# A change to a kernel

A Trainium2 kernel in Tile. Each change is traced through the code before it is run; then its result is given, and at the end why.

## The inputs

From the reference program:

~~~python
D_MODEL = 1024
BATCH = 1
SEQ = 512
DEPTH = 2
CHUNK = 64
EPS = 1e-6
ROPE_BASE = 10000.0
RET_HEADS = 4
RET_DIM = 128
RET_VDIM = 128
ATT_HEADS = 8
ATT_DIM = 64
ATT_LEFT_CHUNKS = 8
REL_CLIP = 128
REL_SIZE = CHUNK - 1 + REL_CLIP + 1
SB_HEADS = 16
SB_DIM = 64
SB_BLOCK = 128
N_EXPERTS = 16
N_GROUPS = 4
TOP_K = 2
D_EXPERT = 512
N_EVEN = (DEPTH + 1) // 2
N_ODD = DEPTH // 2
RET_W = RET_HEADS * RET_DIM
RET_VW = RET_HEADS * RET_VDIM
ATT_W = ATT_HEADS * ATT_DIM
EVEN_IN = 2 * RET_W + 2 * RET_VW + 3 * ATT_W
EVEN_MIX = RET_VW + ATT_W
EVEN_SPLITS = (RET_W, 2 * RET_W, 2 * RET_W + RET_VW, 2 * RET_W + 2 * RET_VW,
               2 * RET_W + 2 * RET_VW + ATT_W, 2 * RET_W + 2 * RET_VW + 2 * ATT_W)
SB_W = SB_HEADS * SB_DIM
ODD_IN = 3 * SB_W
kernel_name = "hybrid_retention_chunkattn_stickbreaking_grouped_moe"
_drawn_inputs = setup_inputs
def setup_inputs(seed: int = 0) -> dict:
    key = jax.random.key(seed)
    ks = jax.random.split(key, 20)
    def nrm(k, shape, s):
        return jax.random.normal(k, shape, jnp.float32) * s
    return {
        "x": nrm(ks[0], (BATCH, SEQ, D_MODEL), 1.0),
        "c": nrm(ks[1], (BATCH, D_MODEL), 1.0),
        "ada_w": nrm(ks[2], (DEPTH, D_MODEL, 6 * D_MODEL), 0.5 * D_MODEL ** -0.5),
        "ada_b": nrm(ks[3], (DEPTH, 6 * D_MODEL), 0.02),
        "norm1_g": 1.0 + nrm(ks[4], (DEPTH, D_MODEL), 0.02),
        "norm2_g": 1.0 + nrm(ks[5], (DEPTH, D_MODEL), 0.02),
        "even_w_in": nrm(ks[6], (N_EVEN, D_MODEL, EVEN_IN), D_MODEL ** -0.5),
        "even_w_out": nrm(ks[7], (N_EVEN, EVEN_MIX, D_MODEL), EVEN_MIX ** -0.5),
        "att_q_norm_g": 1.0 + nrm(ks[8], (N_EVEN, ATT_DIM), 0.02),
        "att_k_norm_g": 1.0 + nrm(ks[9], (N_EVEN, ATT_DIM), 0.02),
        "att_rel_bias": nrm(ks[10], (N_EVEN, ATT_HEADS, REL_SIZE), 0.2),
        "odd_w_in": nrm(ks[11], (N_ODD, D_MODEL, ODD_IN), D_MODEL ** -0.5),
        "odd_w_out": nrm(ks[12], (N_ODD, SB_W, D_MODEL), SB_W ** -0.5),
        "router_w": nrm(ks[13], (D_MODEL, N_EXPERTS), D_MODEL ** -0.5),
        "router_b": nrm(ks[14], (N_EXPERTS,), 0.01),
        "exp_w_gate": nrm(ks[15], (DEPTH, N_EXPERTS, D_MODEL, D_EXPERT), D_MODEL ** -0.5),
        "exp_w_up": nrm(ks[16], (DEPTH, N_EXPERTS, D_MODEL, D_EXPERT), D_MODEL ** -0.5),
        "exp_w_down": nrm(ks[17], (DEPTH, N_EXPERTS, D_EXPERT, D_MODEL), D_EXPERT ** -0.5),
    }
def setup_inputs(seed=0):
    import zlib
    import numpy as np
    out = dict(_drawn_inputs(seed))
    spreads = {}
    factors = {'norm1_g': 2.99, 'att_q_norm_g': 8.0, 'att_k_norm_g': 6.861, 'att_rel_bias': 4.237}
    for name, (base, spread) in spreads.items():
        noise = np.random.default_rng([zlib.crc32(name.encode()), seed]).standard_normal(out[name].shape)
        drawn = base * np.exp(spread * noise) if base else spread * noise
        out[name] = __import__('jax').numpy.asarray(drawn.astype(out[name].dtype))
    for name, factor in factors.items():
        out[name] = (out[name] * factor).astype(out[name].dtype)
    return out
~~~

## The kernel

This version passes the check below. Parts that the changes do not touch are left out, as marked.

~~~python
import numpy as np
import concourse.bass as bass
import concourse.bacc as bacc
import concourse.tile as tile
from concourse import mybir
from concourse.bass_utils import run_bass_kernel_spmd
from concourse.masks import make_identity
F32 = mybir.dt.float32
F32R = mybir.dt.float32r
BF = mybir.dt.bfloat16
I32 = mybir.dt.int32
AF = mybir.ActivationFunctionType
ALU = mybir.AluOpType
AX = mybir.AxisListType
# ... lines 15 to 18 left out
NK = 8
NE = 16
# ... lines 21 to 23 left out
NX = 7
NS = 3
NU = 3
LP = NE - NS - 1
NL = 2 + NX
PP = True
NQ = (slice(0, 2), slice(2, 3), slice(3, 4))
OB = 2
# ... lines 32 to 38 stand in the diff
HU = (3,)
XG = 2
BA = ((), ())
MA = 1
MB = 1
XA = ((0,), ())
RG = {1: (0, 1), 3: (2, 3)}
# ... lines 46 to 48 left out
UM = 10
HB = 3
FO = (False, False)
ADV = ((0, 1), (0, 2), (1, 0), (1, 1), (1, 2))
FA = (0, 0, 4, 4)
FE = (0.5, 0.5)
FP = 0
QE = ("A", "A", "A")
HD = 2
# ... lines 58 to 64 stand in the diff
        self.tc, self.nc, self.a, self.taps = tc, tc.nc, a, taps or {}
        self.n = 0
        self.jobs = iter(())
    def nm(self, s):
        self.n += 1
        return f"{s}_{self.n}"
    def tap(self, name, dst, src):
        if name in self.taps:
            self.nc.sync.dma_start(dst(self.taps[name]), src)
    def rsqrt(self, pool, ssum, n, N, tag, more=None):
# ... lines 75 to 77 left out
        if more is None:
            nc.vector.tensor_scalar(m, ssum, N * EPS, None, ALU.add)
        else:
            nc.vector.scalar_tensor_tensor(m, ssum, N * EPS, more, ALU.add, ALU.add)
        nc.vector.tensor_scalar(y, m.bitcast(I32), -0.5, float(0x5F3759DF + ((N.bit_length() - 1) << 22)), ALU.mult, ALU.add)
        nc.vector.tensor_scalar(hh, m, -0.5 / N, None, ALU.mult)
        yf = y.bitcast(F32)
        for _ in range(3):
# ... lines 86 to 94 left out
    def split(self, raw, pool=None, tags=("wh", "wl")):
# ... lines 96 to 98 left out
        nc.vector.tensor_tensor(l, raw, h.bitcast(F32), ALU.subtract)
        return h, l
    def wload(self, src, pool=None, tag="w", t=None):
        if t is None:
            t = (pool or self.ring).tile([128, 1024], F32, tag=tag, name=self.nm("w"))
        sh = src.shape
        dst = t
        if len(sh) == 3:
            dst = t.rearrange("p (k n) -> p k n", k=sh[1])
        self.nc.sync.dma_start(dst, src)
        return t
    def ada_bias(self, v):
        t = self.adap.tile([128, 512], F32, tag="adab", name=self.nm("adab"))
        (self.nc.sync if QA else self.nc.gpsimd).dma_start(t, v[:, None, :].to_broadcast([4, 32, 512]))
        return t
    def ada_first(self, l, qt):
        nc, a = self.nc, self.a
        if qt == 0:
            self.A1[l], self.B1[l] = (self.cst.tile([128, 8], F32, name=f"{n}{l}") for n in ("sc", "sh"))
# ... lines 118 to 132 left out
        sh, sc = self.B1[l][:, ks], self.A1[l][:, ks]
        nc.vector.tensor_tensor(sc, v[:, 1], bT[:, 1], ALU.add)
        nc.vector.scalar_tensor_tensor(sc, sc, 1.0, self.n1g[:, l, ks], ALU.add, ALU.mult)
        nc.vector.tensor_tensor(sh, v[:, 0], bT[:, 0], ALU.add)
    def ada_jobs(self, l, q, dve=False):
# ... lines 138 to 177 left out
        sh = self.cst.tile([128, 2, 4], F32, name=f"sh{l}{q}")
# ... lines 179 to 234 left out
    def proj(self, hT, w, col, mode, pre=(), fill=True, korder=(0, 1, 2, 3)):
        nc = self.nc
        ps = [self.mm.tile([128, 512], F32, tag="mm", name=self.nm("mm")) for _ in range(4)]
        for n, kp in enumerate(korder):
            raw = pre[kp] if kp < len(pre) else self.pslab(w, col, kp)
            wh, wl = self.split(raw)
            for kk in range(2):
                k = kp * 2 + kk
                first, last = n + kk == 0, n == 3 and kk == 1
# ... lines 244 to 254 left out
    def even(self, xsrc):
# ... lines 256 to 264 left out
        self.jobs = self.all_jobs()
# ... lines 266 to 298 left out
        for p in range(4):
            pTs, hs = [], []
            for hh in range(2):
# ... lines 302 to 304 left out
                hs.append((bt, self.sp.tile([128, 1280], F32, tag="s", name=self.nm("s")),
# ... lines 306 to 419 left out
    def outproj(self, l, mix, w, xsrc, dst, korder):
# ... lines 421 to 442 left out
        self.early = [self.u1.tile([128, 1024], F32, tag="u1", name=self.nm("we")) for _ in range(EU)]
# ... lines 444 to 447 left out
        def add(t, ps, half):
# ... lines 449 to 458 left out
            xt = self.xap.tile([128, 4, 128], F32, tag="xt", name=self.nm("xt"), bufs=2)
# ... lines 460 to 470 left out
        W = []
# ... lines 472 to 516 left out
        self.yt, self.g2, self.xg = xs[2], xs[3], xs[0:XG]
# ... lines 518 to 532 left out
    def odd(self, xsrc):
# ... lines 534 to 537 left out
        self.jobs = self.all_jobs()
        mix = []
        off = [0, 129, 386, 771]
        W = 1284
# ... lines 542 to 613 left out
    def gate(self, ts, lp, r, lb):
        nc, sm, n, t0 = self.nc, self.gt, len(ts), ts[0]
        T = lambda shape, tag, dt=F32, **k: sm.tile(shape, dt, tag=tag, name=self.nm(tag), **k)
        if t0 == 0:
            X = lambda shape, tag, dt=F32: self.xt.tile(shape, dt, tag=tag, name=self.nm(tag))
# ... lines 619 to 621 left out
        G = self.g
# ... lines 623 to 630 left out
        sh = [128, n * 4, 4, 4]
# ... lines 632 to 634 left out
        nc.vector.tensor_tensor(gt, vj, vi, ALU.is_gt)
        nc.vector.tensor_tensor(eq, eq, self.low[:, None, :, :].to_broadcast(sh), ALU.mult)
        nc.vector.tensor_tensor(gt, gt, eq, ALU.add)
        rank, is2 = T([128, n * 4, 4], "rank"), T([128, n * 4, 4], "is2")
        nc.vector.tensor_reduce(rank, gt, AX.X, ALU.add)
        nc.vector.scalar_tensor_tensor(is2, rank, 1.5, sel, ALU.is_lt, ALU.mult)
        gs, gm, gm2, fb = T([128, n, 4], "gs"), T([128, n], "gm"), T([128, n], "gm2"), T([128, n, 4], "fb")
        nc.vector.tensor_reduce(gs.rearrange("p t g -> p (t g)"), is2, AX.X, ALU.add)
        nc.vector.tensor_reduce(gm, gs, AX.X, ALU.max)
        if n == 1:
            nc.vector.scalar_tensor_tensor(gs[:, 0], gs[:, 0], gm, self.first, ALU.is_equal, ALU.mult)
            nc.vector.tensor_reduce(gm2, gs, AX.X, ALU.max)
            nc.vector.tensor_scalar(fb[:, 0], gs[:, 0], gm2, None, ALU.is_equal)
        else:
            nc.vector.tensor_tensor(gs, gs, gm[:, :, None].to_broadcast([128, n, 4]), ALU.is_equal)
            nc.vector.tensor_tensor(gs, gs, self.first[:, None, :].to_broadcast([128, n, 4]), ALU.mult)
            nc.vector.tensor_reduce(gm2, gs, AX.X, ALU.max)
            nc.vector.tensor_tensor(fb, gs, gm2[:, :, None].to_broadcast([128, n, 4]), ALU.is_equal)
        rk3 = rank.rearrange("p (t g) j -> p t g j", t=n)
        for i in range(n):
            fbb = fb[:, i, :, None].to_broadcast([128, 4, 4])
            for k in range(2):
                nc.vector.scalar_tensor_tensor(C[:, i, k].rearrange("p (g j) -> p g j", g=4), rk3[:, i], float(k), fbb,
                                               ALU.is_equal, ALU.mult)
# ... lines 659 to 665 left out
        tmp, hi = T(s4, "tmp"), T([128, n, 2], "hi")
        nc.vector.tensor_tensor(tmp, C, self.io128[:, None, None, 0:16].to_broadcast(s4), ALU.mult)
        nc.vector.tensor_reduce(hi, tmp, AX.X, ALU.add)
        tmp2, w, rs = T(s4, "tmp2"), G["w"][:, tr], T([128, n], "rs")
        nc.vector.tensor_tensor(tmp2, C, sc[:, :, None, :].to_broadcast(s4), ALU.mult)
        nc.vector.tensor_reduce(w, tmp2, AX.X, ALU.add)
        nc.vector.tensor_tensor(rs, w[:, :, 0], w[:, :, 1], ALU.add)
        nc.vector.reciprocal(rs, rs)
        nc.vector.tensor_tensor(w, w, rs[:, :, None].to_broadcast([128, n, 2]), ALU.mult)
        mk, R = T([128, n, 2, NE], "mk"), T([128, n, 2, 2, NE], "R")
        nc.vector.tensor_tensor(mk, self.io128[:, None, None, 0:NE].to_broadcast([128, n, 2, NE]),
                                hi[:, :, :, None].to_broadcast([128, n, 2, NE]), ALU.is_equal)
        nc.vector.tensor_tensor(R[:, :, :, 0], mk, self.tok1[:, tr, None, None].to_broadcast([128, n, 2, NE]), ALU.mult)
        nc.vector.tensor_tensor(R[:, :, :, 1], mk, w[:, :, :, None].to_broadcast([128, n, 2, NE]), ALU.mult)
        tmp3, lo = T(s4, "tmp3"), T([128, n, 2], "lo")
        nc.vector.tensor_tensor(tmp3, C, pp[:, :, None, :].to_broadcast(s4), ALU.mult)
        nc.vector.tensor_reduce(lo, tmp3, AX.X, ALU.add)
        pi = self.aux.tile([128, 2, NE], F32, tag="aux", name=self.nm("inv"))
        for t in ts:
            for k in range(2):
                oh = T([128, 128], "oh", bufs=OB)
                nc.vector.tensor_scalar(oh, self.io128, lo[:, t - t0, k:k + 1], None, ALU.is_equal)
# ... lines 688 to 694 left out
    def gate_idx(self):
        return self.indices(self.g["sl"], NE, "", self.gt)
    def indices(self, sl, n, sfx, pool, gidx=None):
# ... lines 698 to 700 left out
        f1 = pool.tile([128, n], F32, tag="f1", name=self.nm("f1"))
        if gidx is None:
            gidx = self.rt.tile([128, n], I32, tag="gidx" + sfx, name=self.nm("gidx"))
        nc.vector.tensor_scalar(z, tk, 0.5, None, ALU.is_lt)
        nc.vector.scalar_tensor_tensor(f1, z, 4096.0, tk, ALU.mult, ALU.add)
        self.last_dve = nc.vector.tensor_scalar(gidx, f1, -1.0, None, ALU.add)
        return gidx, sl
    def counts(self, l):
        nc, sm, G = self.nc, self.xt, self.g
        T = lambda shape, tag, dt=F32: sm.tile(shape, dt, tag=tag, name=self.nm(tag))
        R = lambda shape, tag, dt: self.rt.tile(shape, dt, tag=tag, name=self.nm(tag))
        pc = self.logp.tile([128, 16], F32, tag="log", name=self.nm("cnt"))
        for t in range(NT):
            nc.tensor.matmul(pc, self.ones, G["Cb"][:, t, :], start=(t == 0), stop=(t == 3))
# ... lines 715 to 746 stand in the diff
        nc.vector.tensor_tensor(Pm, pe[:, None, NS:].to_broadcast(sh), self.io128[:, 0:M, None].to_broadcast(sh), ALU.is_equal)
        nc.vector.tensor_tensor(big[0:1, 0], Pm[0:1], self.io128[0:1, None, NS:NE].to_broadcast([1, M, M]), ALU.mult)
        nc.vector.tensor_reduce(pf, big[0:1, 0], AX.X, ALU.add)
        nc.vector.tensor_copy(self.perm, pf)
        (nc.gpsimd if PP else nc.vector).tensor_tensor(big, Pm[:, None, :, :].to_broadcast(s4),
# ... lines 752 to 758 stand in the diff
        ex, cum, xo, own = (T([128, 16], i) for i in ("ex", "cum", "xo", "own"))
        nc.vector.tensor_scalar(ex, n_e, 128.5, None, ALU.is_gt)
        nc.vector.scalar_tensor_tensor(ex, n_e, 256.5, ex, ALU.is_gt, ALU.add)
        nc.vector.scalar_tensor_tensor(ex, n_e, 384.5, ex, ALU.is_gt, ALU.add)
        nc.vector.tensor_scalar(own, pe, LP - 2.0, 32.0, ALU.is_equal, ALU.mult)
        nc.vector.tensor_tensor(own, own, n_e, ALU.add)
        nc.vector.tensor_scalar(own, own, 192.5, None, ALU.is_lt)
        nc.vector.scalar_tensor_tensor(own, pe, LP - NU + 0.5, own, ALU.is_gt, ALU.mult)
        nc.vector.scalar_tensor_tensor(own, pe, float(LP), own, ALU.is_equal, ALU.max)
        nc.vector.tensor_tensor(ex, ex, own, ALU.subtract)
        nc.vector.tensor_scalar(ex, ex, 0.0, None, ALU.max)
# ... lines 770 to 783 stand in the diff
        nc.vector.scalar_tensor_tensor(qq, pos, 383.5, qq, ALU.is_gt, ALU.add)
        nc.vector.tensor_tensor(qa, qq, xo[:, None, :].to_broadcast([128, 4, 16]), ALU.add)
        z, d, li, up = T([128, 4, 16], "z2"), T([128, 4, 16], "d2"), T([128, 16], "li"), T([128, 16], "up")
        nc.vector.tensor_scalar(li, pe, -1.0 - LP, -2.0, ALU.add, ALU.max)
        nc.vector.tensor_scalar(up, pe, LP - 2.0, 64.0, ALU.is_equal, ALU.mult)
        s3 = [128, 4, 16]
        nc.vector.scalar_tensor_tensor(z, qq, 1.0, own[:, None, :].to_broadcast(s3), ALU.is_equal, ALU.mult)
        nc.vector.tensor_tensor(d, li[:, None, :].to_broadcast(s3), qa, ALU.subtract)
        nc.vector.tensor_tensor(d, d, z, ALU.mult)
        nc.vector.tensor_tensor(qa, qa, d, ALU.add)
        nc.vector.tensor_tensor(z, z, up[:, None, :].to_broadcast(s3), ALU.mult)
        nc.vector.scalar_tensor_tensor(qa, qq, 0.5, qa, ALU.is_gt, ALU.mult)
        lo = T([128, 4, 16], "xlo")
        nc.vector.scalar_tensor_tensor(lo, qq, -128.0, pos, ALU.mult, ALU.add)
        nc.vector.tensor_tensor(lo, lo, z, ALU.add)
        tmp, v = T([128, 4, 2, 16], "xtmp"), T([128, 2, 4, 2], "xv")
        for i, src in ((0, qa), (1, lo)):
            nc.vector.tensor_tensor(tmp, G["C"], src[:, :, None, :].to_broadcast([128, 4, 2, 16]), ALU.mult)
            nc.vector.tensor_reduce(v[:, i], tmp, AX.X, ALU.add)
        px = self.logp.tile([128, 2 * NL], F32, tag="log", name=self.nm("xinv"))
        R = T([128, 4, 2, 2, NL], "xR")
        for t in range(NT):
            yield
            for k in range(2):
                for i, val in ((0, self.tok1[:, t:t + 1]), (1, G["w"][:, t, k:k + 1])):
                    nc.vector.tensor_scalar(R[:, t, k, i], self.lists, v[:, 0, t, k:k + 1], val,
                                            ALU.is_equal, ALU.mult)
                oh = sm.tile([128, 128], F32, tag="oh", name=self.nm("oh"), bufs=2)
                nc.vector.tensor_scalar(oh, self.io128, v[:, 1, t, k:k + 1], None, ALU.is_equal)
                nc.tensor.matmul(px, oh, R[:, t, k].rearrange("p a n -> p (a n)"), start=(t + k == 0),
                                 stop=(t == 3 and k == 1))
# ... lines 815 to 820 stand in the diff
        order = []
        for r, tg, n in rings:
            order += [(r, tg)] * n
        wi, si = [0], [0]
        def spool():
            si[0] += 1
            return self.wsp2 if si[0] % (HB + HD) >= HB else self.wsp
        def slab(src, t=None):
            if t is not None:
                return self.wload(src, t=t)
            r, tg = order[wi[0] % len(order)]
            wi[0] += 1
            t = early[tg].pop(0) if early.get(tg) else r.tile([128, 1024], F32, tag=tg, name=self.nm("w"))
            return self.wload(src, t=t)
        def load(e, dyn=False, tiles=(None,) * 8, part=2, sel=range(8)):
            es = bass.ds(e, 1) if dyn else slice(e, e + 1)
            gu = [a[w][l, es].rearrange("a k p n -> p (a k) n") for w in ("w_gate", "w_up")]
            dn = a["w_down"][l, es].rearrange("a f n -> (a f) n")
            GU, Dn = [], []
            if part != 1:
                GU = [slab(gu[i % 2][:, i // 2, :], t) for i, t in zip(sel, tiles)]
            if part != 0:
                Dn = [slab(dn[f * 128:(f + 1) * 128, :], tiles[f]) for f in range(4)]
            return GU[0::2], GU[1::2], Dn
        def col(c):
            tabs, i = (base, c) if c < NS else (self.placed, c - NS) if c < NE else ((self.ovt[2], self.ovt[1]), c - NE)
            return tabs[0][:, i:i + 1], tabs[1][:, 1, i:i + 1]
        def gather(c, X, n=128):
            nc.gpsimd.indirect_dma_start(out=X[0:n], out_offset=None, in_=self.hbuf[0:S, :],
                                         in_offset=bass.IndirectOffsetOnAxis(ap=col(c)[0][0:n], axis=0),
                                         bounds_check=S - 1, oob_is_err=False)
            return X
        early = dict(u1=self.early, u=[self.u.tile([128, 1024], F32, tag="u", name=self.nm("we")) for _ in range(UM - 3)])
        fix = [self.u.tile([128, 2, 4, 128], F32R, tag="u", name=self.nm("fix")) for _ in range(3)]
        fewT = m.tile([128, 16, 64], F32, tag="fewT", name=self.nm("fewT"), bufs=1)
        def turn(src, n, tag, tiles, raw):
            full = {}
            for g in range(n // 4):
# ... lines 859 to 870 left out
                nc.vector.tensor_tensor(H[:, 1, a:b], pt[:, a:b], H[:, 0, a:b].bitcast(F32), ALU.subtract)
            return tiles, full
        def xT(X, mode=BA):
            return turn(X, 8, "xT", fix[0:2], [2 * kp + i for kp in mode[0] for i in range(2)])
        def act(c, pg, pu, he=None):
            if he is None:
                he = m.tile([128, 512], F32, tag="he", name=self.nm("he"), bufs=1)
            nc.scalar.activation(he, pg, AF.Silu)
            nc.vector.scalar_tensor_tensor(he, pu, col(c)[1], he, ALU.mult, ALU.mult)
            return he
        def scatter(y, idx):
            nc.gpsimd.indirect_dma_start(out=dst[:, :], out_offset=bass.IndirectOffsetOnAxis(ap=idx, axis=0),
                                         in_=y, in_offset=None, bounds_check=S - 1, oob_is_err=False, compute_op=ALU.add)
        def finish(c, pd, y=None):
            y = self.yt if y is None else y
            for h in range(2):
                s = slice(h * 512, (h + 1) * 512)
                nc.vector.tensor_tensor(y[:, s], pd[h], self.g2[:, s], ALU.mult)
            scatter(y, col(c)[0])
        def bank(tag="mm"):
            return self.mm.tile([128, 512], F32, tag="mm", name=self.nm("mo"))
        def stageA(c, XT, G, U, mid=None, more=None, he=None):
            XT, full = XT
            pg, pu = bank(), bank()
            t = None
            for kp in range(4):
                if kp == MA and mid:
                    t = mid()
                if 2 * kp not in full:
                    gh, gl = self.split(G[kp], spool())
                    uh, ul = self.split(U[kp], spool())
                if more and kp == 0:
                    more.turn()
                for kk in range(2):
                    k = kp * 2 + kk
                    s = slice(kk * 512, (kk + 1) * 512)
                    st, sp = (k == 0), (k == NK - 1)
                    if k in full:
                        nc.tensor.matmul(pg, full[k], G[kp][:, s], start=st, stop=sp)
                        nc.tensor.matmul(pu, full[k], U[kp][:, s], start=st, stop=sp)
                        continue
                    xh, xl = XT[k // 4][:, 0, k % 4, :], XT[k // 4][:, 1, k % 4, :]
                    nc.tensor.matmul(pg, xh, gh[:, s], start=st, stop=False)
                    nc.tensor.matmul(pg, xh, gl[:, s], start=False, stop=False)
                    nc.tensor.matmul(pu, xh, uh[:, s], start=st, stop=False)
                    nc.tensor.matmul(pu, xh, ul[:, s], start=False, stop=False)
                    nc.tensor.matmul(pg, xl, gh[:, s], start=False, stop=sp)
                    nc.tensor.matmul(pu, xl, uh[:, s], start=False, stop=sp)
                    if more:
                        more.a(k, (gh[:, s], gl[:, s]), (uh[:, s], ul[:, s]))
            he = act(c, pg, pu, he)
            if more:
                more.act()
            return he, t
        def heT(he, mode=BA, f=2):
            return turn(he, 4, "heT", fix[f:f + 1], mode[1])
        def stageB(c, ht, Dn, mid=None, at=MB, more=None, yo=None):
            (t,), full = ht
            pd = [bank(), bank()]
            r, parts = None, []
            for f in range(4):
                if f == at and mid:
                    r = mid()
                st, sp = f == 0, f == 3
                if f in full:
                    tri = ((full[f], Dn[f]),)
                else:
                    dh, dl = self.split(Dn[f], spool())
                    tri = ((t[:, 0, f], dh), (t[:, 0, f], dl), (t[:, 1, f], dh))
                for i, (x, y) in enumerate(tri):
                    for h in range(2):
                        nc.tensor.matmul(pd[h], x, y[:, h * 512:(h + 1) * 512], start=(st and i == 0),
                                         stop=(sp and i == len(tri) - 1))
                if more:
                    parts.append((f, dh, dl))
            finish(c, pd, yo)
            if more:
                more.b(parts)
                more.end()
            return r
        def slot(dt=F32, shape=(128, 1024)):
            r, tg = order[wi[0] % len(order)]
# ... lines 953 to 964 stand in the diff
                for k in range(m):
                    nc.tensor.transpose(pt[:, k, :], src[:, k * 128:(k + 1) * 128], self.ident[u.o, u.o])
                nc.scalar.copy(dst, pt)
            def turn(u):
                u.turned(u.X, 8, u.xt)
            def turn2(u):
                u.turned(u.he, 4, u.ht)
            def beside(u, ps, x, ys, st, sp):
                w, k = 8 * u.n, 64 // u.n
                for i, r in enumerate(u.at):
                    nc.tensor.matmul(ps[r, 0:w], x, ys[i // k][:, (i % k) * w:(i % k + 1) * w], start=st, stop=sp,
                                     tile_position=(0, r.start))
            def a(u, G, U, mid=None):
                ps, t = bank(), None
                for kp in range(4):
                    if kp == MA and mid:
                        t = mid()
                    for kk in range(2):
                        k, s = kp * 2 + kk, slice(kk * 512, (kk + 1) * 512)
                        u.beside(ps, u.xt[:, k], (U[kp][:, s], G[kp][:, s]), k == 0, k == NK - 1)
                w, h = 8 * u.n, len(u.at) // 2
                for i in range(h):
                    s = slice(i * w, (i + 1) * w)
                    nc.scalar.activation(u.he[:, s], ps[u.at[h + i], 0:w], AF.Silu)
                    nc.vector.scalar_tensor_tensor(u.he[:, s], ps[u.at[i], 0:w], u.w[u.o], u.he[:, s], ALU.mult, ALU.mult)
                return t
            def b(u, Dn, mid=None):
                pd, t = bank(), None
                for f in range(4):
                    if f == MB and mid:
                        t = mid()
                    u.beside(pd, u.ht[:, f], (Dn[f][:, 0:512], Dn[f][:, 512:1024]), f == 0, f == 3)
# ... lines 997 to 1004 stand in the diff
                u.c, u.X, u.he = c, X, X[:, 0:512]
                u.xt = xt
            def turn(u):
                turn(u.X, 8, "xT", u.xt, [])
            def banks(u):
                u.p = [self.logp.tile([128, 512], F32, tag="log", name=self.nm("uo")),
                       self.aux.tile([128, 512], F32, tag="aux", name=self.nm("uo"))]
            def a(u, k, g, up):
                if k == 0:
                    u.banks()
                for i, (x, j) in enumerate(((0, 0), (0, 1), (1, 0))):
                    for p, y in zip(u.p, (g[j], up[j])):
                        nc.tensor.matmul(p, u.xt[k // 4][:, x, k % 4, :], y, start=(k == 0 and i == 0),
                                         stop=(k == NK - 1 and i == 2))
            def act(u):
                act(u.c, *u.p, u.he)
            def turn2(u):
                u.ht = u.xt[0]
                turn(u.he, 4, "heT", [u.ht], [])
            def b(u, parts):
                u.banks()
                for q in range(2):
                    for f, dh, dl in parts:
                        for i, (x, y) in enumerate(((0, dh), (0, dl), (1, dh))):
                            nc.tensor.matmul(u.p[q], u.ht[:, x, f, :], y[:, q * 512:(q + 1) * 512],
                                             start=(f == 0 and i == 0), stop=(f == 3 and i == 2))
            def end(u):
                finish(u.c, u.p, u.X)
        def get(p, c, n=128):
            return gather(c, self.xg[p % XG], n)
        X0, X1 = get(0, 0), get(1, 1)
        W, held = {}, []
        for e in range(3):
            W[e] = load(e, part=0, sel=range(min(8, HO - wi[0])))[:2]
            held += [x for y in zip(*W[e]) for x in y] + W[e][0][len(W[e][1]):]
            if e == 1:
                D0 = load(0, part=1)[2]
# ... lines 1042 to 1055 stand in the diff
            ti, lv, more = [0], v % 10 // 2, v % 2
            seq = [0, 1, 2] + [NS + r for r in PL[lv]]
            at = {c: p for p, c in enumerate(seq)}
# ... lines 1059 to 1073 stand in the diff
                Ws[p] = load(*which(p), nxt(8), 0)[:2]
            jobs = {}
# ... lines 1076 to 1082 stand in the diff
                    return None
                if p in few:
                    job(p).turn()
                    return None
                return xT(Xs[p])
            def turnH(p):
                if p in few:
                    job(p).turn2()
                    return None
                r = heT(he, BA, 2 if p < NE - 1 else 1)
# ... lines 1093 to 1095 left out
            def A(p, XT, mid):
                un = units.get(p)
                if p in few:
                    return job(p).a(*Ws[p], mid)
                full = un if isinstance(un, Full) else None
                _, t = stageA(seq[p], XT, *Ws[p], mid, full, he)
# ... lines 1102 to 1105 left out
            def B(p, ht, mid):
                if p in few:
# ... lines 1108 to 1110 left out
                y = self.xg[(p - 1) % XG] if p == NE - 1 else None
                r = stageB(seq[p], ht, Ds[p], mid, MB, full, y)
                if un and not full:
                    un.b(Ds[p])
                return r
            A(0, turnX(0), None)
            self.places()
            XT = turnX(1)
# ... lines 1119 to 1125 stand in the diff
                if e + 1 < NE:
                    h = A(e + 1, XT, lambda: turnH(e))
                    Ds[e + 1] = load(*which(e + 1), nxt(4), 1)[2]
                if e + 3 < NE:
                    loadW(e + 3)
                if e == 0:
                    nc.sync.dma_start(self.g2, g2.partition_broadcast(128))
# ... lines 1133 to 1138 stand in the diff
                    units[at[NE - 1]] = Full(NE, xtra[0], sp)
                    units[at[NE - 2]] = Few(64, NE + 1, xtra[1], 0)
                    units[at[NE - 3]] = Few(32, NE + 1, xtra[1], 64, idx=self.ovt[3])
                if e < NE - 2:
                    XT = B(e, h, lambda: turnX(e + 2))
                elif e == NE - 2:
# ... lines 1145 to 1184 stand in the diff
    N = Net(tc, a, taps)
    with ExitStack() as es:
        P = lambda name, bufs, **k: es.enter_context(tc.tile_pool(name=name, bufs=bufs, **k))
        N.cst = cst = P("cst", 1)
        N.sm = P("sm", 2)
        N.rt = P("rt", 1)
        N.ring = P("ring", RW)
        N.u = P("um", UM)
        N.u1 = P("u1", 8)
        dram = P("dram", 1, space=bass.MemoryType.DRAM)
        N.mod = mod = dram.tile([2, 6144], F32, name="mod")
        xbuf = dram.tile([S, D], F32, name="xbuf")
        N.hbuf = dram.tile([S, D], F32, name="hbuf")
        out = a["out"]
        N.ident = cst.tile([128, 128], F32, name="ident")
        make_identity(nc, N.ident)
        c = cst.tile([128, 8], F32, name="c")
        nc.sync.dma_start(c, a["c"])
        N.cs = cs = cst.tile([128, 8], F32, name="cs")
        N.ones32 = cst.tile([128, 32], F32, name="ones32")
        nc.gpsimd.memset(N.ones32, 1.0)
        nc.scalar.activation(cs, c, AF.Silu)
        N.crep = cst.tile([128, 8, 32], F32, name="crep")
        nc.vector.tensor_copy(N.crep, cs[:, :, None].to_broadcast([128, 8, 32]))
        N.n1g = cst.tile([128, 2, 8], F32, name="n1g")
        nc.gpsimd.dma_start(N.n1g, a["n1g"])
        N.n2g = cst.tile([128, 2, 8], F32, name="n2g")
        nc.gpsimd.dma_start(N.n2g, a["n2gT"])
        N.bT = cst.tile([128, 16], F32, name="bT")
        nc.gpsimd.dma_start(N.bT, a["ada_bT"])
        N.qkg = cst.tile([128, 2], F32, name="qkg")
        nc.gpsimd.dma_start(N.qkg, a["qkg"])
        nc.vector.tensor_scalar(N.qkg[:, 0:1], N.qkg[:, 0:1], 0.125, None, ALU.mult)
        N.rw = cst.tile([128, 8, 16], F32, name="rw")
        nc.gpsimd.dma_start(N.rw, a["router_w"].rearrange("(k p) e -> p k e", p=128))
        N.rb = cst.tile([128, 16], F32, name="rb")
        nc.gpsimd.dma_start(N.rb, a["router_b"].partition_broadcast(128))
        N.io128 = cst.tile([128, 128], F32, name="io128")
        nc.gpsimd.iota(N.io128, [[1, 128]], base=0, channel_multiplier=0, allow_small_or_imprecise_dtypes=True)
        N.tok1 = cst.tile([128, 4], F32, name="tok1")
        nc.gpsimd.iota(N.tok1, [[128, 4]], base=1, channel_multiplier=1, allow_small_or_imprecise_dtypes=True)
        N.zero16 = cst.tile([128, 16], F32, name="zero16")
        nc.gpsimd.memset(N.zero16, 0.0)
        N.ties = cst.tile([128, NE - NS], F32, name="ties")
        nc.gpsimd.iota(N.ties, [[1, NE - NS]], base=0, channel_multiplier=0, allow_small_or_imprecise_dtypes=True)
        nc.vector.tensor_scalar(N.ties, N.ties, 1.0 / 32, None, ALU.mult)
        N.lists = cst.tile([128, NL], F32, name="lists")
# ... lines 1232 to 1239 stand in the diff
        N.low = cst.tile([128, 4, 4], F32, name="low")
        nc.gpsimd.memset(N.low, 0.0)
        for i in range(1, 4):
            nc.gpsimd.memset(N.low[:, i, 0:i], 1.0)
        N.ones = cst.tile([128, 128], BF, name="ones")
        nc.gpsimd.memset(N.ones, 1.0)
        N.tri = cst.tile([128, 128], BF, name="tri")
        nc.gpsimd.affine_select(N.tri, N.ones, [[1, 128]], ALU.is_gt, 0.0, base=0, channel_multiplier=-1)
        N.identb = cst.tile([128, 128], BF, name="identb")
        make_identity(nc, N.identb)
        N.maskb = cst.tile([128, 128], BF, name="maskb")
        nc.gpsimd.memset(N.maskb, 0.0)
        nc.gpsimd.affine_select(N.maskb, N.maskb, [[-1, 128]], ALU.is_gt, NEG, base=0, channel_multiplier=1)
        N.A1, N.B1, N.B2 = [None] * 2, [None] * 2, [None] * 2
        def front(l):
            xs, dst = (a["x"], xbuf) if l == 0 else (xbuf, out)
            ep, er = ExitStack(), ExitStack()
            def P2(st, name, bufs, **k):
                return st.enter_context(tc.tile_pool(name=f"{name}{l}", bufs=bufs, reuse_waits="tile", **k))
# ... lines 1259 to 1266 left out
            def jobs():
                for ll, q in ((0, 1), (0, 2), (1, 0)) if l == 0 else ((1, 1), (1, 2)):
                    yield from N.ada_jobs(ll, q, (ll, q) in ADV)
            N.all_jobs = jobs
            N.sp = P2(er, "sp", 2, side="right")
# ... lines 1272 to 1290 left out
            N.xt = P2(eb, "xt", 1, side="right")
# ... lines 1292 to 1307 left out
def prep(inp):
# ... lines 1309 to 1311 left out
    r["c"] = f(f(inp["c"])[0].reshape(8, 128).T)
# ... lines 1313 to 1316 left out
    r["ada_bT"] = f(r["ada_b"][0, 0:2048].reshape(16, 128).T)
# ... lines 1318 to 1338 left out
    same, later = (m // 64) == (n // 64), (n // 64) > (m // 64)
# ... lines 1340 to 1352 left out
~~~

## The check

Each version is built for the chip and then run in the instruction-level simulator with its race detector on. The run must end, and the outputs must be finite and agree with the reference within bounds. A version can fail by a data race, a semaphore race, a deadlock, NaN or inf, wrong values, a read of memory that it has not written, or a refusal by the build. The simulator fills memory that was never written with NaN and refuses most reads of bytes that still belong to an earlier tile. Tile gives a tile its slot at its first write; tiles of one tag take their slots in the order in which the code first writes them, while other ready work may be reordered; a deadlock over slots is found when the kernel is built.

## Change 1, to the kernel above

~~~diff
--- before.py
+++ after.py
@@ -32,7 +32,7 @@
 RW = 13
 R5 = 3
 R6 = 2
-HO = 25
+HO = 27
 QA = 1
 QB = 4
 EU = 4
@@ -58,7 +58,7 @@
 SM = (32, 64)
 LV = ((0, 0), (0, 5), (6, 9))
 AO = ((15, 5, 4, 2), (12, 2, 4, 5))
-PL = (tuple(range(13)), (5, 6, 0, 7, 8, 1, 9, 10, 2, 11, 12, 3, 4), (0, 9, 1, 6, 10, 2, 11, 3, 12, 7, 4, 8, 5))
+PL = (tuple(range(13)), (5, 6, 0, 7, 8, 1, 9, 10, 2, 11, 12, 3, 4), (0, 9, 1, 6, 10, 2, 11, 3, 12, 7, 8, 4, 5))
 FN = (1, 3)
 class Net:
     def __init__(self, tc, a, taps=None):
@@ -715,32 +715,37 @@
         n_e = self.n_e = T([128, 16], "n_e")
         nc.vector.tensor_copy(n_e, pc)
         M = NE - NS
-        few, ns, c3, kf, f1 = T([1, 3, M], "few"), T([1, 3], "ns"), T([1, 3], "c3"), T([1, 3], "kf"), T([1, 1], "fst")
-        nc.vector.tensor_tensor(few, n_e[0:1, None, NS:].to_broadcast([1, 3, M]),
-                                self.lims[:, 0:3, None].to_broadcast([1, 3, M]), ALU.is_lt)
+        few, ns, c6, kf, f1 = T([1, 6, M], "few"), T([1, 6], "ns"), T([1, 6], "c6"), T([1, 4], "kf"), T([1, 3], "fst")
+        nc.vector.tensor_tensor(few, n_e[0:1, None, NS:].to_broadcast([1, 6, M]),
+                                self.lims[:, 0:6, None].to_broadcast([1, 6, M]), ALU.is_lt)
         nc.vector.tensor_reduce(ns, few, AX.X, ALU.add)
-        nc.vector.tensor_tensor(c3, ns, self.lims[:, 3:6], ALU.is_gt)
+        nc.vector.tensor_tensor(c6, ns, self.lims[:, 6:12], ALU.is_gt)
         nc.vector.tensor_scalar(kf[:, 0:1], ns[:, 1:2], LV[1][1] - 0.5, 2.0, ALU.is_gt, ALU.mult)
-        nc.vector.scalar_tensor_tensor(kf[:, 1:2], c3[:, 0:1], 2.0, c3[:, 1:2], ALU.mult, ALU.mult)
-        nc.vector.scalar_tensor_tensor(kf[:, 2:3], kf[:, 0:1], 1.0, c3[:, 2:3], ALU.add, ALU.subtract)
+        nc.vector.scalar_tensor_tensor(kf[:, 1:2], c6[:, 0:1], 2.0, c6[:, 1:2], ALU.mult, ALU.mult)
+        nc.vector.scalar_tensor_tensor(kf[:, 2:3], ns[:, 2:3], M - 0.5, kf[:, 0:1], ALU.is_lt, ALU.add)
         nc.vector.tensor_tensor(kf[:, 2:3], kf[:, 2:3], kf[:, 1:2], ALU.add)
-        nc.vector.tensor_reduce(f1, n_e[0:1, 0:FN[l]], AX.X, ALU.max)
-        nc.vector.tensor_scalar(f1, f1, SM[1] + 0.5, 10.0, ALU.is_lt, ALU.mult)
-        nc.vector.scalar_tensor_tensor(f1, kf[:, 2:3], float(AO[l][0] % 10), f1, ALU.is_equal, ALU.mult)
+        nc.vector.tensor_reduce(f1[:, 0:1], n_e[0:1, 0:FN[l]], AX.X, ALU.max)
+        nc.vector.tensor_scalar(f1[:, 0:1], f1[:, 0:1], SM[1] + 0.5, 10.0, ALU.is_lt, ALU.mult)
+        nc.vector.scalar_tensor_tensor(f1[:, 0:1], kf[:, 2:3], float(AO[l][0] % 10), f1[:, 0:1], ALU.is_equal, ALU.mult)
+        nc.vector.scalar_tensor_tensor(kf[:, 3:4], f1[:, 0:1], 1.0, kf[:, 2:3], ALU.add, ALU.add)
+        nc.vector.tensor_reduce(f1[:, 1:2], n_e[0:1, 0:NS], AX.X, ALU.max)
+        nc.vector.tensor_reduce(f1[:, 2:3], c6[:, 2:6], AX.X, ALU.min)
+        nc.vector.scalar_tensor_tensor(f1[:, 1:2], f1[:, 1:2], 128.5, f1[:, 2:3], ALU.is_lt, ALU.mult)
         self.kase = R([1, 1], "kase", I32)
-        self.last_kase = nc.vector.tensor_tensor(self.kase, f1, kf[:, 2:3], ALU.add)
+        nc.vector.tensor_tensor(self.kase, kf[:, 3:4], f1[:, 1:2], ALU.mult)
+        self.pe = T([128, 16], "pe")
+        nc.gpsimd.memset(self.pe[:, 0:NS], 0.0)
         self.perm = R([1, M], "perm", I32)
         self.placed = (R([128, M], "gidxp", I32), R([128, 2, M], "slp", F32))
         self.ovt = (R([1, NX + 1], "cnt", I32), R([128, 2, NL], "slx", F32), R([128, NL], "gidxx", I32), R([64, 1], "low64", I32))
     def places(self):
         nc, sm, n_e = self.nc, self.xt, self.n_e
         T = lambda shape, tag, dt=F32: sm.tile(shape, dt, tag=tag, name=self.nm(tag))
-        pe = self.pe = T([128, 16], "pe")
+        pe = self.pe
         M = NE - NS
         sh, s4 = [128, M, M], [128, 2, M, M]
         key, Pm, big, pf = T([128, M], "key"), T(sh, "Pm"), T(s4, "big"), T([1, M], "pf")
         gidx, slp = self.placed
-        nc.gpsimd.memset(pe[:, 0:NS], 0.0)
         nc.vector.tensor_tensor(key, n_e[:, NS:], self.ties, ALU.add)
         nc.vector.tensor_tensor(Pm, key[:, None, :].to_broadcast(sh), key[:, :, None].to_broadcast(sh), ALU.is_lt)
         nc.vector.tensor_reduce(pe[:, NS:], Pm, AX.X, ALU.add)
@@ -752,7 +757,7 @@
                                                        self.g["sl"][:, :, None, NS:].to_broadcast(s4), ALU.mult)
         nc.vector.tensor_reduce(slp, big, AX.X, ALU.add)
         self.indices(slp, M, "p", sm, gidx)
-    def overflow(self):
+    def overflow(self, lists):
         nc, sm, G = self.nc, self.xt, self.g
         T = lambda shape, tag, dt=F32: sm.tile(shape, dt, tag=tag, name=self.nm(tag))
         n_e, pe = self.n_e, self.pe
@@ -770,14 +775,9 @@
         nc.vector.tensor_tensor_scan(cum, ex, self.zero16, 0.0, ALU.add, ALU.add)
         nc.vector.tensor_tensor(xo, cum, ex, ALU.subtract)
         nc.vector.tensor_tensor(xo, xo, own, ALU.subtract)
-        xid, xe = T([1, NX, 16], "xid"), T([1, NX + 1], "xe")
-        nc.vector.tensor_tensor(xid, cum[0:1, None, :].to_broadcast([1, NX, 16]),
-                                self.io128[0:1, 0:NX, None].to_broadcast([1, NX, 16]), ALU.is_le)
-        nc.vector.tensor_reduce(xe[:, 0:NX], xid, AX.X, ALU.add)
-        nc.vector.tensor_scalar(xe[:, 0:NX], xe[:, 0:NX], 15.0, None, ALU.min)
-        nc.vector.tensor_copy(xe[:, NX:NX + 1], cum[0:1, 15:16])
         cnt, slx, gidx, low64 = self.ovt
-        nc.vector.tensor_copy(cnt, xe)
+        if lists:
+            self.lists_of(cum, cnt)
         pos, qq, qa = G["pos"], T([128, 4, 16], "qq"), T([128, 4, 16], "qa")
         nc.vector.tensor_scalar(qq, pos, 127.5, None, ALU.is_gt)
         nc.vector.scalar_tensor_tensor(qq, pos, 255.5, qq, ALU.is_gt, ALU.add)
@@ -815,6 +815,15 @@
         nc.vector.tensor_copy(slx, px.rearrange("p (a n) -> p a n", a=2))
         self.indices(slx, NL, "x", sm, gidx)
         nc.vector.tensor_copy(low64, gidx[64:128, 1:2])
+    def lists_of(self, cum, cnt):
+        nc = self.nc
+        xid, xe = (self.xt.tile(sh, F32, tag=tag, name=self.nm(tag)) for sh, tag in (([1, NX, 16], "xid"), ([1, NX + 1], "xe")))
+        nc.vector.tensor_tensor(xid, cum[0:1, None, :].to_broadcast([1, NX, 16]),
+                                self.io128[0:1, 0:NX, None].to_broadcast([1, NX, 16]), ALU.is_le)
+        nc.vector.tensor_reduce(xe[:, 0:NX], xid, AX.X, ALU.add)
+        nc.vector.tensor_scalar(xe[:, 0:NX], xe[:, 0:NX], 15.0, None, ALU.min)
+        nc.vector.tensor_copy(xe[:, NX:NX + 1], cum[0:1, 15:16])
+        nc.vector.tensor_copy(cnt, xe)
     def moe(self, l, base, dst, g2):
         nc, tc, a, m = self.nc, self.tc, self.a, self.mo
         rings = [(self.ring, "w", RW), (self.ring5, "w5", R5), (self.u1, "u1", EU), (self.u, "u", UM - 3), (self.u1, "u1", 8 - EU - 2 - XG), (self.ring6, "w6", R6)]
@@ -953,12 +962,13 @@
             wi[0] += 1
             return r.tile(list(shape), dt, tag=tg, name=self.nm("t"))
         class Few:
-            def __init__(u, n, c, X, o, he=None, y=None, idx=None, last=0):
+            def __init__(u, n, c, X, o, he=None, y=None, idx=None, last=0, yo=None):
                 u.X, u.o, u.n = X[o:o + n], slice(o, o + n), n
                 u.at = [slice((o + i) % 128, (o + i) % 128 + n) for i in range(0, 128, n)]
                 u.xt, u.ht = fewT[:, 0:8, 0:n], fewT[:, 8 + 4 * last:12 + 4 * last, 0:n]
                 u.he = (X if he is None else he)[u.o, 0:512]
-                u.y, (i, u.w) = X if y is None else y, col(c)
+                yo = o if yo is None else yo
+                u.y, (i, u.w) = (X if y is None else y)[yo:yo + n], col(c)
                 u.idx = i[0:n] if idx is None else idx[0:n]
             def turned(u, src, m, dst):
                 pt = self.aux.tile([128, m, u.n], F32, tag="aux", name=self.nm("tr"))
@@ -997,8 +1007,8 @@
                 w = 8 * u.n
                 for i, r in enumerate(u.at):
                     s = slice(i * w, (i + 1) * w)
-                    nc.vector.tensor_tensor(u.y[u.o, s], pd[r, 0:w], self.g2[r, s], ALU.mult)
-                scatter(u.y[u.o], u.idx)
+                    nc.vector.tensor_tensor(u.y[:, s], pd[r, 0:w], self.g2[r, s], ALU.mult)
+                scatter(u.y, u.idx)
                 return t
         class Full:
             def __init__(u, c, X, xt):
@@ -1042,14 +1052,12 @@
                 held += D0
         self.counts(l)
         he = m.tile([128, 512], F32, tag="he", name=self.nm("he"), bufs=1)
-        xtra = early["u"]
-        wi[0] += len(xtra)
-        w0 = wi[0]
-        for t in (he, fewT[:, 0], *xtra):
+        xtra, w0 = held[-2:], wi[0]
+        for t in (he, fewT[:, 0]):
             nc.gpsimd.memset(t[0:1, 0:1], 0.0)
         for t in fix:
             nc.scalar.copy(t[0:1, 0, 0, 0:1], self.ident[0:1, 0:1])
-        kase = nc.values_load(self.kase[0:1, 0:1], min_val=0, max_val=15)
+        kase = nc.values_load(self.kase[0:1, 0:1], min_val=0, max_val=16)
         def place(c):
             return nc.sync.value_load(self.perm[0:1, c - NS:c - NS + 1], min_val=0, max_val=NE - 1)
         def rest(v):
@@ -1059,15 +1067,21 @@
             few = {at[NS + r]: SM[r >= LV[lv][0]] for r in range(LV[lv][1])}
             few.update({p: SM[1] for p in range(FN[l] if v > 9 else 0)})
             wi[0] = w0
-            own = [slot(F32R if more else F32) for _ in range(len(order) - len(held) - len(xtra))]
-            ring = held if more else xtra + own + held
+            own = [slot() for _ in range(len(order) - len(held))]
+            ring = own + held
             Ws, Ds, Xs = {0: W[0], 1: W[1]}, {0: D0}, {0: X0, 1: X1}
             units = {}
-            if more:
-                sp = [t.rearrange("p (a k n) -> p a k n", a=2, k=4) for t in own]
             def nxt(n):
-                ti[0] += n
-                return [ring[(ti[0] - n + i) % len(ring)] for i in range(n)]
+                r = []
+                while len(r) < n:
+                    if ti[0] == len(ring):
+                        ti[0] = 0
+                        if more and len(ring) == len(order):
+                            for t in own + xtra:
+                                ring.remove(t)
+                    r.append(ring[ti[0]])
+                    ti[0] += 1
+                return r
             def which(p):
                 return (seq[p], False) if p < NS else (place(seq[p]), True)
             def loadW(p):
@@ -1076,7 +1090,7 @@
             def job(p):
                 if p not in jobs:
                     y = self.yt if p < NE - 1 else self.xg[(p - 1) % XG]
-                    jobs[p] = Few(few[p], seq[p], self.xg[p % XG], 0, he, y, last=int(p == NE - 1))
+                    jobs[p] = Few(few[p], seq[p], self.xg[p % XG], 0, he, y, last=int(p == NE - 1), yo=64 * (p % 2))
                 return jobs[p]
             def turnX(p):
                 if p >= NE:
@@ -1119,7 +1133,7 @@
             n2 = 8 - len(W[2][0]) - len(W[2][1])
             G, U, _ = load(2, False, nxt(n2), 0, range(8 - n2, 8))
             Ws[2] = (W[2][0] + U, W[2][1] + G) if n2 % 2 else (W[2][0] + G, W[2][1] + U)
-            steps = self.overflow()
+            steps = self.overflow(v == 1) if more else iter(())
             for e in range(NE):
                 if e:
                     next(steps, None)
@@ -1133,6 +1147,7 @@
                 if e < NE - 2:
                     Xs[e + 2] = get(e + 2, seq[e + 2], few.get(e + 2, 128))
                 if e == 5 and more:
+                    sp = [slot(F32R).rearrange("p (a k n) -> p a k n", a=2, k=4) for _ in own]
                     for i in (1, 0):
                         nc.gpsimd.memset(xtra[i], 0.0)
                         gather(NE + i, xtra[i])
@@ -1145,40 +1160,37 @@
                     h = B(e, h, lambda: turnH(e + 1))
                 else:
                     B(e, h, None)
+        def lists():
+            cnt = self.ovt[0]
+            nx = nc.values_load(cnt[0:1, NX:NX + 1], min_val=0, max_val=NX)
+            xid = [nc.sync.value_load(cnt[0:1, j:j + 1], min_val=0, max_val=NE - 1) for j in range(NX)]
+            sets = (held[0:8], held[8:16])
+            def ahead(j):
+                gather(NE + 2 + j, self.xg[j % XG])
+                load(xid[j], True, sets[j % 2], 0)
+            def extras(j):
+                W = sets[j % 2]
+                with tc.If(nx > j):
+                    Dn = load(xid[j], True, held[16:20], 1)[2]
+                    stageA(NE + 2 + j, xT(self.xg[j % XG], XA), W[0::2], W[1::2], he=he)
+                    if j + 1 < NX:
+                        with tc.If(nx > j + 1):
+                            ahead(j + 1)
+                    stageB(NE + 2 + j, heT(he, XA), Dn)
+                    if j + 1 < NX:
+                        extras(j + 1)
+            with tc.If(nx > 0):
+                ahead(0)
+            extras(0)
         def pick(vs):
             if not vs:
-                return rest(1)
-            with tc.If(kase == vs[0]) as some:
+                rest(1)
+                return lists()
+            with tc.If(kase == vs[0] + 1) as some:
                 rest(vs[0])
             with some.Else():
                 pick(vs[1:])
         pick(AO[l])
-        cnt = self.ovt[0]
-        nx = nc.values_load(cnt[0:1, NX:NX + 1], min_val=0, max_val=NX)
-        xid = [nc.sync.value_load(cnt[0:1, j:j + 1], min_val=0, max_val=NE - 1) for j in range(NX)]
-        pools = []
-        while len(pools) < 20:
-            pools.append(order[wi[0] % len(order)])
-            wi[0] += 1
-        xw = [r.tile([128, 1024], F32, tag=tg, name=self.nm("xw")) for r, tg in pools]
-        sets = (xw[0:8], xw[8:16])
-        def ahead(j):
-            gather(NE + 2 + j, self.xg[j % XG])
-            load(xid[j], True, sets[j % 2], 0)
-        def extras(j):
-            W = sets[j % 2]
-            with tc.If(nx > j):
-                Dn = load(xid[j], True, xw[16:20], 1)[2]
-                he, _ = stageA(NE + 2 + j, xT(self.xg[j % XG], XA), W[0::2], W[1::2])
-                if j + 1 < NX:
-                    with tc.If(nx > j + 1):
-                        ahead(j + 1)
-                stageB(NE + 2 + j, heT(he, XA), Dn)
-                if j + 1 < NX:
-                    extras(j + 1)
-        with tc.If(nx > 0):
-            ahead(0)
-        extras(0)
 def body(tc, a, taps=None):
     from contextlib import ExitStack
     nc = tc.nc
@@ -1232,8 +1244,9 @@
         nc.gpsimd.iota(N.lists, [[1, NL]], base=-1, channel_multiplier=0, allow_small_or_imprecise_dtypes=True)
         for i in range(2):
             nc.gpsimd.memset(N.lists[:, i:i + 1], -1.0 - i)
-        N.lims = cst.tile([1, 6], F32, name="lims")
-        for i, v in enumerate((SM[0] + 0.5, SM[1] + 0.5, 128.5, LV[2][0] - 0.5, LV[2][1] - 0.5, NE - NS - 0.5)):
+        N.lims = cst.tile([1, 12], F32, name="lims")
+        lims = [*SM, 128, 160, 192, 256]
+        for i, v in enumerate([v + 0.5 for v in lims] + [v - 0.5 for v in (*LV[2], *range(NE - NS - NU, NE - NS + 1))]):
             nc.gpsimd.memset(N.lims[:, i:i + 1], v)
         N.first = cst.tile([128, 4], F32, name="first")
         nc.gpsimd.iota(N.first, [[-1, 4]], base=4, channel_multiplier=0, allow_small_or_imprecise_dtypes=True)
~~~

### Trace

1. The hunks in order.
   - HO goes from 25 to 27: the number of slabs loaded ahead.
   - PL[2] swaps ranks 4 and 8.
   - counts: tiles few, ns, c6, kf and f1 are widened, kase becomes 0 or the old case + 1, and pe is created here with its memset.
   - places: pe is taken over from counts.
   - overflow(lists): the list counts move to lists_of, which writes cnt.
   - Few: gains yo, a row offset into y.
   - moe: xtra = held[-2:] instead of early["u"]; kase max_val is 16.
   - rest: own, ring and nxt are rewritten; overflow runs only with `more`; sp comes from new slot(F32R) calls at e == 5.
   - The extras move into lists(), run only after the last rest(1), over held tiles.
   - lims grows to 12.

2. counts. lims holds 32.5, 64.5, 128.5, 160.5, 192.5, 256.5, then 5.5, 8.5, 9.5, 10.5, 11.5, 12.5: 6 + 2 + 4 = 12, which fills [1, 12]. `c6[:, 2:6]` asks for at least 10 experts ≤ 128, 11 ≤ 160, 12 ≤ 192 and 13 ≤ 256; the min reduces [1, 4] to f1[:, 2:3]. kf[:, 2:3] is (ns[2] < 12.5) + kf[0], the old 1 − c3[2] + kf[0]. Each column is written before it is read. kase is at most (15 + 1)·1 = 16, which max_val=16 covers, and the tests `kase == vs[0] + 1` agree.

3. Is overflow safe to drop for even v? Even v needs ns[2] = 13, and f1[:, 1:2] needs all static counts < 128.5, so no token lies past 128. For odd v outside the fallback, ranks 10, 11 and 12 hold at most 160, 192 and 256, which is what `own` accepts (n + 32 ≤ 192 at rank LP − 2, 192 at rank 11, always at rank 12). cnt is read only in lists(), after rest(1), where overflow(True) writes it. Closed.

4. pe. `nc.gpsimd.memset(self.pe[:, 0:NS], 0.0)` now stands in counts, places fills NS:16, and overflow reads it after that. Tile orders these accesses. Closed.

5. Few. For p = 13, yo = 64 and n = 64, so u.y = yt[64:128]; `for i, r in enumerate(u.at)` with w = 512 writes columns 0:512 and 512:1024, so all the scattered rows are written. Both inputs, pd and g2, start at the same r. For p = 15 the rows are xg[0][64:64+n]. For the units yo = o, the former rows. Data at row 64 with indices at row 0 was already the form of the low64 unit. Closed.

6. Slab order. rings give 13 "w", 3 "w5", EU = 4 "u1", UM − 3 = 7 "u", 8 − 4 − 2 − 2 = 0 "u1" and 2 "w6": len(order) = 13 + 3 + 4 + 7 + 0 + 2 = 29. The loads ahead take 8 (wi 8), 8 (wi 16), D0's 4 (wi 20), then min(8, 27 − 20) = 7 (wi 27). So held has 27 tiles, and held[0:13] fill all 13 bufs of tag "w". held[25:27] are the last two "u" tiles, and 7 + 3 fix fill UM = 10. n2 = 8 − 4 − 3 = 1, odd; `W[2][1] + G` receives the one remaining up slab. Correct.

7. rest. wi is set to w0 = 27. `own = [slot() for _ in range(len(order) - len(held))]` takes order[27] and order[28], both "w6", and leaves wi = 29. slab with a given t returns before it changes wi, so nxt never moves it.

8. nxt by hand. n2: ring[0] = own[0]. e = 0: Ds[1] takes own[1] and held 0–2, Ws[3] held 3–10. e = 1: Ds[2] held 11–14, Ws[4] held 15–22. e = 2: Ds[3] held 23–26, ti = 29; the next call resets ti, and with `more` removes own and xtra, leaving held[0:25]. Ws[5] takes held 0–7. e = 3: Ds[4] 8–11, Ws[6] 12–19. e = 4: Ds[5] 20–23, Ws[7] 24 and 0–6. e = 5: Ds[6] 7–10, Ws[8] 11–18. Each is overwritten only after its A or B stands in the code. xtra last held Ds[3], read by B(3), before the memset at e = 5. Closed.

9. sp: which slots do `sp = [slot(F32R)... for _ in own]` name? slot reads `order[wi[0] % len(order)]` with wi = 29: 29 % 29 = 0, then 30 % 29 = 1. Both are (self.ring, "w"), not the "w6" slots that own gave up. Before the change sp was a view of own itself and asked for no slot.

10. Could a "w" slot be free at the first write of sp? The pool has RW = 13 bufs, and all belong to held[0:13], which remain in the ring: e = 6 gives Ds[7] 19–22 and Ws[9] 23, 24 and 0–5; e = 7 gives Ds[8] 6–9 and Ws[10] 10–17. sp is first written by Full.turn, called in stageA at p = at[NE − 1], which for PL[2] is 3 + 8 = 11, inside A(11) at e = 10. After that Ds[11] to Ds[15] and Ws[13] to Ws[15] still go into held. Moreover the Else branches and lists() use held again.

11. Does some held "w" tile end early enough? At e = 10 after A(11), four slabs for Ds[11] and eight for Ws[13] are taken, and the later steps keep cycling all 25 tiles. Even one unused for the rest of this branch is named again by the Else's rest, whose ring is own + held. A tile's release depends on all its accessors, so none of the 13 is released before A(11). For the fallback v = 1, with PL[0] = range(13), rank 12 stands at p = 15: sp is written in A(15) at e = 14, and lists() still loads into held[0:16], so all 13 remain live there too.

12. The cycle. The write of sp waits for the release of a "w" tile; that release waits for all the tile's loads and matmuls, which stand before the If and in both its arms, and so for the whole If/Else that contains the write. The first branch traced, v = 15, already has it (15 % 10 // 2 = 2, more = 1). No data value matters, as the slots are allocated at the build.

13. Weighing. The case logic, the row offsets and the slab reuse hold up. The certain fault is that sp asks for two more tiles of tag "w" while all 13 slots are owned by tiles still needed later, on every schedule. The build should find a deadlock over slots.

Verdict before the run: it deadlocks (chance of passing: 5 in 100).

### Result

The version deadlocked.

~~~text
DeadlockException: Deadlock detected!
Tile t_760_4089 (needed by I-4858, InstTensorCopy from kernel.py::879) is waiting for a slot of tag 'w' of pool 'ring' (bufs=13); all of that tag's slots are held by w_588_3029, w_589_3031, w_590_3033, w_591_3035, w_592_3037, w_593_3039, w_594_3041, w_595_3043, w_596_3045, w_597_3047, w_598_3049, w_599_3051, w_600_3053.
Tile wh_860_4935 (needed by I-4937, InstTensorCopy from kernel.py::98) is waiting for a slot of tag 'wh' of pool 'wsp0' (bufs=3); all of that tag's slots are held by wh_845_4845, wh_847_4849, wh_858_4931.
Tile wh_864_4967 (needed by I-4969, InstTensorCopy from kernel.py::98) is waiting for a slot of tag 'wh' of pool 'wsp20' (bufs=2); all of that tag's slots are held by wh_854_4899, wh_856_4903.
If the tiles on a line above must be live at the same time, raise bufs= for their tag or give some of them another tag.
  line 1362, in kernel: with tile.TileContext(nc) as tc:
~~~

## Trying a fix

Step 9 found it: t_760 is the first sp tile, drawn at wi = 29, hence tag 'w', whose 13 bufs w_588 to w_600 keep. The wh lines follow from that wait. A repair can give sp the two "w6" slots that own leaves, order[27] and order[28].

~~~diff
--- before.py
+++ after.py
@@ -1148,4 +1148,5 @@
                     Xs[e + 2] = get(e + 2, seq[e + 2], few.get(e + 2, 128))
                 if e == 5 and more:
+                    wi[0] = w0
                     sp = [slot(F32R).rearrange("p (a k n) -> p a k n", a=2, k=4) for _ in own]
                     for i in (1, 0):
~~~

With wi back at 27, both sp tiles take tag "w6". The tiles of own last serve Ws[2] and Ds[1], and nxt drops them at its first wrap, so their slots come free before Full.turn writes sp. The space total is unchanged, and the next rest resets wi itself. The remaining risk is a second fault that the deadlock hid, in the new case logic, the row offsets or lists(); the code traced shows none. Chance of passing: 83 in 100.

The patched version passed the check.

The run confirms that the deadlock over slots is gone and that outputs agree, though the patched version was not run on a chip. The patch cures the fault and gives up neither an overlap nor a part of the change. Putting `wi[0] = w0` directly after `own` would serve equally. That t_760 is the "first" `sp` tile rests on left-out lines of `turn`.

## Why change 1 failed

By the text of the check, a tile gets its slot at its first write; until another tile of its tag is released, a full tag has none to give. Before the change, `sp` was a view of the `own` tiles and needed no slot of its own, and `ring = held if more` kept weight loads away from them.

On a chip. The build stops while the instructions are being ordered, so no program exists and nothing reaches a chip.

The trace in hindsight. Steps 9 to 12 decided it: the wrapped index leads to a tag whose slots all have later users.

Recounted: 13 + 3 + 4 + 7 + 0 + 2 = 29 slabs, 27 held, two `own`, and 25 ring tiles after the removal.

Step 10's first write of `sp` is likely the message's I-4858, a copy, but `Full.turn` runs through lines of `turn` that are left out.

To carry over. When a change takes a new tile from a rotating slot list, compute the index modulo the list length and check that the tag it lands on has a free slot, or one whose holder's last use does not have to wait for the new tile's first write.
